# A change to a kernel

A Trainium2 kernel in Tile for eight cores. Each change is traced through the code before it is run; then its result is given, and at the end why.

## The inputs

From the reference program:

~~~python
D_MODEL = 1024
BATCH = 1
SEQ = 2048
DEPTH = 1
HEAD_DIM = 128
DN_HEADS = D_MODEL // 256
DN_WIDTH = DN_HEADS * HEAD_DIM
CONV_WIDTH = 4
CHUNK = 64
SWA_GROUPS = ((128, 1), (512, 4), (2048, 16))
N_GROUPS = 3
SWA_HEADS = D_MODEL // 256
SWA_WIDTH = SWA_HEADS * HEAD_DIM
ROPE_DIM = HEAD_DIM // 4
ROPE_THETA = 500000.0
N_BRANCHES = 2
EPS = 1e-6
NEG_INF = -1e30
IN_SIZES = (3 * DN_WIDTH, DN_WIDTH, DN_HEADS, DN_HEADS,
            N_GROUPS * SWA_WIDTH, N_GROUPS * SWA_WIDTH, N_GROUPS * SWA_WIDTH, SWA_WIDTH,
            N_BRANCHES * D_MODEL)
IN_COLS = sum(IN_SIZES)
kernel_name = "hybrid_gated_deltanet_dilated_swa_block"
_drawn_inputs = setup_float32
def setup_float32(seed: int = 0) -> dict:
    key = jax.random.key(0)
    ks = jax.random.split(key, 13)
    f32 = jnp.float32
    x = jax.random.normal(ks[0], (BATCH, SEQ, D_MODEL), f32)
    norm_w = 1.0 + 0.02 * jax.random.normal(ks[1], (DEPTH, D_MODEL), f32)
    w_in = jax.random.normal(ks[2], (DEPTH, D_MODEL, IN_COLS), f32) * D_MODEL ** -0.5
    conv_w = jax.random.normal(ks[3], (DEPTH, CONV_WIDTH, 1, 3 * DN_WIDTH), f32) * CONV_WIDTH ** -0.5
    dn_a_log = jnp.log(jax.random.uniform(ks[4], (DEPTH, DN_HEADS), f32, 1.0, 16.0))
    dn_dt_bias = 0.1 * jax.random.normal(ks[5], (DEPTH, DN_HEADS), f32)
    dn_norm_w = 1.0 + 0.02 * jax.random.normal(ks[6], (DEPTH, HEAD_DIM), f32)
    q_norm_w = 1.0 + 0.02 * jax.random.normal(ks[7], (DEPTH, N_GROUPS, HEAD_DIM), f32)
    k_norm_w = 1.0 + 0.02 * jax.random.normal(ks[8], (DEPTH, N_GROUPS, HEAD_DIM), f32)
    w_branch_dn = jax.random.normal(ks[9], (DEPTH, DN_WIDTH, D_MODEL), f32) * DN_WIDTH ** -0.5
    w_branch_swa = jax.random.normal(ks[10], (DEPTH, SWA_WIDTH, D_MODEL), f32) * SWA_WIDTH ** -0.5
    w_out = jax.random.normal(ks[11], (DEPTH, D_MODEL, D_MODEL), f32) * D_MODEL ** -0.5
    return {"x": x, "norm_w": norm_w, "w_in": w_in, "conv_w": conv_w, "dn_a_log": dn_a_log,
            "dn_dt_bias": dn_dt_bias, "dn_norm_w": dn_norm_w, "q_norm_w": q_norm_w, "k_norm_w": k_norm_w,
            "w_branch_dn": w_branch_dn, "w_branch_swa": w_branch_swa, "w_out": w_out}
def setup_float32(seed=0):
    import zlib
    import numpy as np
    out = dict(_drawn_inputs(seed))
    spreads = {}
    factors = {'norm_w': 5.165,
     'dn_a_log': 3.44,
     'dn_dt_bias': 8.0,
     'dn_norm_w': 8.0,
     'q_norm_w': 8.0,
     'k_norm_w': 8.0}
    for name, (base, spread) in spreads.items():
        noise = np.random.default_rng([zlib.crc32(name.encode()), seed]).standard_normal(out[name].shape)
        drawn = base * np.exp(spread * noise) if base else spread * noise
        out[name] = __import__('jax').numpy.asarray(drawn.astype(out[name].dtype))
    for name, factor in factors.items():
        out[name] = (out[name] * factor).astype(out[name].dtype)
    return out
def setup_inputs():
    return {k: jnp.asarray(v).astype(jnp.bfloat16) for k, v in setup_float32(0).items()}
~~~

## The kernel

This version passes the check below. Parts that the changes do not touch are left out, as marked.

~~~python
import numpy as np
import ml_dtypes
import concourse.bass as bass
import concourse.tile as tile
from concourse import mybir
BF = mybir.dt.bfloat16
F32 = mybir.dt.float32
ALU = mybir.AluOpType
AF = mybir.ActivationFunctionType
AX = mybir.AxisListType
GROUPS = [list(range(8))]
NEG = -1e30
SCALE = 128.0 ** -0.5
EPS = 1e-6
C_Q, C_K, C_V, C_Z, C_BA = 0, 512, 1024, 1536, 2048
C_SQ, C_SK, C_SV, C_SZ, C_G = 2056, 3592, 5128, 6664, 7176
def input_shard_spec():
    return {}
def _constants():
    bf = ml_dtypes.bfloat16
    p = np.arange(128)[:, None]
    f = np.arange(128)[None, :]
    parts = {}
    parts["ident"] = (p == f).astype(np.float32)
    prev = np.where(f >= p, 0.0, NEG)
    own = np.where(f <= p, 0.0, NEG)
    parts["mask"] = np.concatenate([prev, own], 1)
    parts["ltm"] = np.where(f >= p, 0.0, NEG)
    for s in (1, 2, 4, 8, 16, 32, 64):
        m = -((p // (2 * s) == f // (2 * s)) & ((p // s) % 2 == 1) & ((f // s) % 2 == 0)).astype(np.float32)
        parts["nm%d" % s] = m
        if s == 1:
            parts["nmT1"] = m.T
    sel = np.zeros((128, 8, 128), np.float32)
    for k in range(8):
        sel[k, k, :] = 0.5
    parts["sel"] = sel.reshape(128, 1024)
    offs, o = {}, 0
    for k, v in parts.items():
        offs[k] = (o, v.shape[1])
        o += v.shape[1]
    cb = np.concatenate(list(parts.values()), 1).astype(bf)
    parts32 = {}
    parts32["identf"] = (p == f).astype(np.float32)
    parts32["tri"] = (p <= f).astype(np.float32)
    parts32["ones"] = np.ones((128, 128), np.float32)
    parts32["pair"] = (p // 2 == np.arange(64)[None, :]).astype(np.float32)
    parts32["par"] = (p % 2 == np.arange(2)[None, :]).astype(np.float32)
    parts32["nhalf"] = np.full((128, 16), -0.5, np.float32)
    parts32["half"] = np.full((128, 8), 0.5, np.float32)
    offs32, o = {}, 0
    for k, v in parts32.items():
        offs32[k] = (o, v.shape[1])
        o += v.shape[1]
    cf = np.concatenate(list(parts32.values()), 1).astype(np.float32)
    inv = 500000.0 ** (-np.arange(0, 32, 2, dtype=np.float64) / 32)
    pc = np.zeros((8, 128, 97), np.float32)
    pm = np.zeros((8, 128, 256), np.float32)
    for c in range(8):
        for t in range(3):
            pos = (c * 256 - 128 + t * 128 + np.arange(128)) % 2048
            ang = (pos[:, None].astype(np.float32) * inv[None, :].astype(np.float32)).astype(np.float64)
            pc[c, :, t * 32:t * 32 + 16] = np.cos(ang)
            pc[c, :, t * 32 + 16:t * 32 + 32] = np.sin(ang)
        pc[c, :, 96] = 0.0 if c == 0 else 1.0
        pm[c] = np.concatenate([prev if c > 0 else np.full((128, 128), NEG), own], 1)
    return cb, offs, cf, offs32, pc, pm.astype(bf)
def kernel(tc, ins, outs):
# ... lines 69 to 71 left out
    cb_d = nc.inline_tensor(cb_np, name="tab_bf")
    cf_d = nc.inline_tensor(cf_np, name="tab_f32")
    pc_d = nc.inline_tensor(pc_np, name="tab_core")
    pm_d = nc.inline_tensor(pm_np, name="tab_mask")
    pid = nc.partition_id()
    x_in = ins["x"]
# ... lines 78 to 84 left out
    ):
        def ps(tag, shape=(128, 512), dt=F32, name="ps"):
            return pp.tile(list(shape), dt, tag=tag, name=name, bufs={"pj": 3, "dn": 2, "at": 3}[tag])
        xt = bp.tile([128, 3, 1024], BF, name="xt")
        cb = cp.tile([128, cb_np.shape[1]], BF, name="cb")
        cf = cp.tile([128, cf_np.shape[1]], F32, name="cf")
        pc = cp.tile([128, 97], F32, name="pc")
        pm = cp.tile([128, 256], BF, name="pm")
        rows = cp.tile([63, 128], BF, name="rows")
        nc.sync.dma_start(out=cb[:, 0:128], in_=cb_d[:, 0:128])
        nc.sync.dma_start(out=xt[:, 1:3, :], in_=x_in[0, bass.ds(pid * 256, 256), :].rearrange("(t p) d -> p t d", p=128))
        nc.sync.dma_start(out=xt[:, 0, :], in_=x_in[0, bass.ds(((pid + 7) % 8) * 256 + 128, 128), :])
        nc.scalar.dma_start(out=rows[0:8, :], in_=ins["norm_w"][0].rearrange("(k p) -> k p", p=128))
        nc.scalar.dma_start(out=rows[8:56, :], in_=ins["conv_w"][0, :, 0, :].rearrange("j (c p) -> (j c) p", p=128))
        nc.scalar.dma_start(out=rows[56:57, :], in_=ins["dn_norm_w"][:, :])
        nc.scalar.dma_start(out=rows[57:60, :], in_=ins["q_norm_w"][0])
        nc.scalar.dma_start(out=rows[60:63, :], in_=ins["k_norm_w"][0])
        nc.scalar.dma_start(out=cf[:], in_=cf_d[:, :])
        nc.scalar.dma_start(out=pc[:], in_=pc_d[bass.ds(pid, 1), :, :].rearrange("o p f -> (o p) f"))
        nc.scalar.dma_start(out=cb[:, 128:], in_=cb_d[:, 128:])
        nc.scalar.dma_start(out=pm[:], in_=pm_d[bass.ds(pid, 1), :, :].rearrange("o p f -> (o p) f"))
        w32 = cp.tile([128, 2, 3, 32], BF, name="w32")
        nc.scalar.dma_start(out=w32[:, 0], in_=ins["q_norm_w"][0][:, 0:32].partition_broadcast(128))
        nc.scalar.dma_start(out=w32[:, 1], in_=ins["k_norm_w"][0][:, 0:32].partition_broadcast(128))
        dnp = cp.tile([128, 2, 4], BF, name="dnp")
        nc.scalar.dma_start(out=dnp[:, 0], in_=ins["dn_a_log"][0].partition_broadcast(128))
        nc.scalar.dma_start(out=dnp[:, 1], in_=ins["dn_dt_bias"][0].partition_broadcast(128))
        def CB(k, rows_=128):
            o, n = OB[k]
            return cb[0:rows_, o:o + n]
        def CF(k, rows_=128):
            o, n = OF[k]
            return cf[0:rows_, o:o + n]
        ident = CB("ident")
        def wload(c0, n, eng=None):
            w = wp.tile([128, 8, 512], BF, name="w", tag="w")
            (eng or nc.sync).dma_start(out=w[:, :, 0:n], in_=w_in[:, :, c0:c0 + n])
            return w
        wba = cp.tile([128, 8, 8], BF, name="wba")
        nc.sync.dma_start(out=wba[:], in_=w_in[:, :, C_BA:C_BA + 8])
        def rstd(dst, ss, scale, eps, n):
            tmp = sp.tile([128, n], F32, name="rs_tmp", tag="rs_tmp%d" % n)
            nc.vector.tensor_scalar(out=tmp[:], in0=ss, scalar1=scale, scalar2=eps, op0=ALU.mult, op1=ALU.add)
            nc.gpsimd.tensor_tensor(out=dst, in0=tmp[:], in1=CF("nhalf")[:, 0:n], op=ALU.pow)
        pw_ps = ps("at", (128, 64), BF)
        nc.tensor.transpose(pw_ps[:, 0:63], rows[:], ident[0:63, 0:63])
        pw = cp.tile([128, 63], F32, name="pw")
        nc.vector.tensor_copy(out=pw[:], in_=pw_ps[:, 0:63])
        junk = cp.tile([128, 128], BF, name="junk")
        xsq = bp.tile([128, 3072], BF, name="xsq", tag="gz1")
        xss = cp.tile([128, 3], F32, name="xss")
        xr = cp.tile([128, 3], F32, name="xr")
        for t in (1, 2, 0):
            nc.scalar.activation(out=xsq[:, 0:1024], in_=xt[:, t, :], func=AF.Square, accum_out=xss[:, t:t + 1])
        rstd(xr[:], xss[:], 1.0 / 1024, EPS, 3)
        nc.vector.tensor_tensor(out=xr[:, 0:1], in0=xr[:, 0:1], in1=pc[:, 96:97], op=ALU.mult)
        dx = cp.tile([128, 3, 128], BF, name="dx")
        for t in range(3):
            nc.vector.tensor_scalar(out=dx[:, t, :], in0=ident, scalar1=xr[:, t:t + 1], scalar2=None, op0=ALU.mult)
        hT = bp.tile([128, 8, 384], BF, name="hT", tag="hT")
        for k in range(8):
            hp = ps("at")
            for t in range(3):
                nc.tensor.matmul(hp[:, t * 128:(t + 1) * 128], lhsT=xt[:, t, k * 128:(k + 1) * 128], rhs=dx[:, t, :], start=True, stop=True)
            if k % 2:
                nc.scalar.activation(out=hT[:, k, :], in_=hp[:, 0:384], func=AF.Copy, scale=pw[:, k:k + 1])
            else:
                nc.vector.tensor_scalar(out=hT[:, k, :], in0=hp[:, 0:384], scalar1=pw[:, k:k + 1], scalar2=None, op0=ALU.mult)
        rtab = bp.tile([128, 2, 3, 3, 2, 32], F32, name="rtab", tag="rt")
# ... lines 154 to 164 left out
        weff = cp.tile([128, 3], F32, name="weff")
        nc.vector.tensor_tensor(out=weff[:], in0=pw[:, 57:60], in1=pw[:, 60:63], op=ALU.mult)
        nc.vector.memset(weff[0:32, :], 1.0)
        def own(k, t):
            return hT[:, k, 128 + t * 128:256 + t * 128]
        ba_ps = ps("at", (128, 2, 8))
# ... lines 171 to 174 left out
        ba = sc.tile([128, 2, 8], F32, name="ba")
        nc.vector.tensor_copy(out=ba[:], in_=ba_ps[:])
        th = sc.tile([128, 2, 4], F32, name="th")
        nc.scalar.activation(out=th[:], in_=ba[:, :, 0:4], func=AF.Tanh, scale=0.5)
        beta = sc.tile([128, 8], F32, name="beta")
        nc.vector.tensor_scalar(out=beta[:], in0=th[:].rearrange("p a b -> p (a b)"), scalar1=0.5, scalar2=0.5, op0=ALU.mult, op1=ALU.add)
        sb = sc.tile([128, 8], F32, name="sb")
        nc.gpsimd.tensor_tensor(out=sb[:], in0=beta[:], in1=CF("half"), op=ALU.pow)
        ea = sc.tile([128, 4], F32, name="ea")
        nc.scalar.activation(out=ea[:], in_=dnp[:, 0, :], func=AF.Exp)
        av = sc.tile([128, 2, 4], F32, name="av")
        nc.vector.tensor_tensor(out=av[:], in0=ba[:, :, 4:8], in1=dnp[:, 1:2, :].broadcast_to([128, 2, 4]), op=ALU.add)
        an = sc.tile([128, 2, 4], F32, name="an")
        nc.vector.scalar_tensor_tensor(out=an[:], in0=av[:], scalar=-1.0, in1=av[:], op0=ALU.mult, op1=ALU.min)
        ex = sc.tile([128, 2, 4], F32, name="ex")
        nc.scalar.activation(out=ex[:], in_=an[:], func=AF.Exp)
        ln = sc.tile([128, 2, 4], F32, name="ln")
        nc.scalar.activation(out=ln[:], in_=ex[:], func=AF.Ln, bias=1.0)
        spl = sc.tile([128, 2, 4], F32, name="spl")
        nc.vector.scalar_tensor_tensor(out=spl[:], in0=av[:], scalar=0.0, in1=ln[:], op0=ALU.max, op1=ALU.add)
        g0_ = sc.tile([128, 2, 4], F32, name="g0_")
        nc.vector.tensor_tensor(out=g0_[:], in0=spl[:], in1=ea[:].unsqueeze(1).broadcast_to([128, 2, 4]), op=ALU.mult)
        gg = sc.tile([128, 2, 4], F32, name="gg")
        nc.vector.tensor_scalar(out=gg[:], in0=g0_[:], scalar1=-1.0, scalar2=-110.0, op0=ALU.mult, op1=ALU.max)
        with tc.sbuf_pool(name="dnw", bufs=2) as dp:
            diag = dp.tile([128, 48, 128], BF, name="diag", bufs=1)
            for j in range(48):
                nc.gpsimd.tensor_scalar(out=diag[:, j, :], in0=ident, scalar1=pw[:, 8 + j:9 + j], scalar2=0.0, op0=ALU.mult, op1=ALU.add)
            rawT = dp.tile([128, 12, 259], BF, name="rawT", bufs=1)
# ... lines 204 to 214 left out
            for t in range(2):
                hs = slice(t * 4, t * 4 + 4)
                tg = dp.tile([128, 4, 128], F32, name="tg", tag="f5", bufs=2)
# ... lines 218 to 221 left out
                gcp = ps("at", (128, 4))
                nc.tensor.matmul(gcp[:], lhsT=CF("tri"), rhs=gg[:, t, :], start=True, stop=True)
                gc = dp.tile([128, 4], F32, name="gc", tag="gc")
                nc.vector.tensor_copy(out=gc[:], in_=gcp[:])
                ngc = dp.tile([128, 4], F32, name="ngc", tag="ngc")
                nc.vector.tensor_scalar(out=ngc[:], in0=gc[:], scalar1=-1.0, scalar2=None, op0=ALU.mult)
                dg = dp.tile([128, 4], F32, name="dg", tag="dg")
                nc.vector.tensor_tensor(out=dg[:], in0=gr[:, :, 127], in1=gc[:], op=ALU.subtract)
                egc = dp.tile([128, 4], F32, name="egc", tag="egc")
                edg = dp.tile([128, 4], F32, name="edg", tag="edg")
                egl = bp.tile([128, 4], F32, name="egl%d" % t)
# ... lines 233 to 235 left out
                egr = dp.tile([128, 4, 128], BF, name="egr", tag="egr")
                nc.scalar.activation(out=egr[:], in_=gr[:], func=AF.Exp)
                dta = dp.tile([128, 4, 128], F32, name="dta", tag="f5", bufs=2)
                nc.vector.tensor_tensor(out=dta[:], in0=gr[:], in1=CB("ltm").unsqueeze(1).broadcast_to([128, 4, 128]), op=ALU.add)
                DT = dp.tile([128, 4, 128], BF, name="DT", tag="DT")
# ... lines 241 to 243 left out
                for s in range(3):
# ... lines 245 to 249 left out
                    tt = dp.tile([128, 512], F32, name="tt", tag="f5", bufs=2)
                    nc.scalar.activation(out=tt[:], in_=cps[:], func=AF.Tanh, scale=0.5)
                    y = dp.tile([128, 4, 128], BF, name="y", tag="y%d" % s, bufs=1)
                    nc.vector.scalar_tensor_tensor(out=y[:].rearrange("p a b -> p (a b)"), in0=tt[:], scalar=1.0, in1=cps[:], op0=ALU.add, op1=ALU.mult)
                    y2.append(y)
                ss = dp.tile([128, 2, 4], F32, name="ssd", tag="ssd")
                for s in range(2):
                    sq = dp.tile([128, 4, 128], BF, name="sq", tag="b5")
                    nc.vector.tensor_tensor(out=sq[:], in0=y2[s][:], in1=y2[s][:], op=ALU.mult)
                    nc.vector.tensor_reduce(out=ss[:, s, :], in_=sq[:], axis=AX.X, op=ALU.add)
                rr = dp.tile([128, 8], F32, name="rr", tag="rr")
                rstd(rr[:], ss[:].rearrange("p a b -> p (a b)"), 1.0, 4 * EPS, 8)
                rk = dp.tile([128, 4], F32, name="rk", tag="rk")
                nc.vector.tensor_tensor(out=rk[:], in0=rr[:, 4:8], in1=sb[:, hs], op=ALU.mult)
                qh = dp.tile([128, 4, 128], BF, name="qh", tag="qh", bufs=1)
                kt = dp.tile([128, 4, 128], BF, name="kt", tag="kt", bufs=1)
                vk = dp.tile([128, 4, 2, 128], BF, name="vk", tag="vk", bufs=1)
                kd = bp.tile([128, 4, 128], BF, name="kd%d" % t)
# ... lines 268 to 277 left out
                kqT = dp.tile([128, 4, 2, 128], BF, name="kqT", tag="kqT", bufs=1)
                nc.scalar.activation(out=kqT[:], in_=tp[:], func=AF.Copy)
                qgT = bp.tile([128, 4, 128], BF, name="qgT%d" % t)
                nc.vector.tensor_tensor(out=qgT[:], in0=kqT[:, :, 1, :], in1=egr[:], op=ALU.mult)
                LT = dp.tile([128, 4, 128], BF, name="LT", tag="LT", bufs=2)
                AT = bp.tile([128, 4, 128], BF, name="AT%d" % t)
# ... lines 284 to 293 left out
                L = dp.tile([128, 4, 128], BF, name="L", tag="L")
                nc.scalar.activation(out=L[:], in_=lp[:], func=AF.Copy)
                def bc(k):
                    return CB(k).unsqueeze(1).broadcast_to([128, 4, 128])
                nL = {}
                def make_nl(s):
                    nL[s] = dp.tile([128, 4, 128], BF, name="nL", tag="nL", bufs=2)
                    nc.gpsimd.tensor_tensor(out=nL[s][:], in0=L[:], in1=bc("nm%d" % s), op=ALU.mult)
                T = dp.tile([128, 4, 128], BF, name="T", tag="T%d" % t, bufs=2)
                TT = dp.tile([128, 4, 128], BF, name="TT", tag="TT%d" % t, bufs=2)
                t0 = dp.tile([128, 4, 128], BF, name="t0", tag="b5")
                nc.vector.tensor_tensor(out=t0[:], in0=L[:], in1=bc("nm1"), op=ALU.mult)
                nc.vector.tensor_tensor(out=T[:], in0=t0[:], in1=bc("ident"), op=ALU.add)
                t1 = dp.tile([128, 4, 128], BF, name="t1", tag="b5")
                nc.vector.tensor_tensor(out=t1[:], in0=LT[:], in1=bc("nmT1"), op=ALU.mult)
                nc.vector.tensor_tensor(out=TT[:], in0=t1[:], in1=bc("ident"), op=ALU.add)
                for s in (2, 4, 8, 16, 32, 64):
# ... lines 311 to 314 left out
                    Z = dp.tile([128, 4, 128], BF, name="Z", tag="Z", bufs=2)
# ... lines 316 to 319 left out
                    TTn = dp.tile([128, 4, 128], BF, name="TT", tag="TT%d" % t, bufs=2)
                    nc.vector.tensor_tensor(out=TTn[:], in0=tp1[:], in1=TT[:], op=ALU.add)
                    if s != 64:
# ... lines 323 to 325 left out
                        Tn = dp.tile([128, 4, 128], BF, name="T", tag="T%d" % t, bufs=2)
                        nc.vector.tensor_tensor(out=Tn[:], in0=tp2[:], in1=T[:], op=ALU.add)
                        T = Tn
                    TT = TTn
                uw = bp.tile([128, 4, 2, 128], BF, name="uw%d" % t)
# ... lines 331 to 339 left out
                wT = bp.tile([128, 4, 128], BF, name="wT%d" % t)
                nc.vector.tensor_copy(out=wT[:], in_=wtp[:])
                st_dn.append(dict(uw=uw, wT=wT, kd=kd, qgT=qgT, AT=AT, egl=egl))
            send = bp.tile([128, 2, 4, 128], BF, name="send")
            d0, d1 = st_dn
            B1 = dp.tile([128, 4, 128], BF, name="B1", tag="TT0", bufs=2)
            M1 = dp.tile([128, 4, 128], BF, name="M1", tag="T0", bufs=2)
            M2T = dp.tile([128, 4, 128], BF, name="M2T", tag="T1", bufs=2)
            B2 = dp.tile([128, 4, 128], BF, name="B2", tag="TT1", bufs=2)
# ... lines 349 to 374 left out
        gath = bp.tile([128, 8, 1024], BF, name="gath", tag="g16")
        with tc.collective(replica_groups=GROUPS, shared_outs=[gath[:]], sems=1) as cc:
            (recv,) = cc.sems
            inc = cc.remote_dma_broadcast_einops(gath[:], send[:].rearrange("p a h d -> p (a h d)"), remote_sem=recv, repeat="R p f -> S p R f")
            cc.wait_inc(recv, inc, acquire=[gath[:]])
        a2a_in = {1: bp.tile([128, 8, 384], BF, name="a2a_in1", tag="gz1"), 2: bp.tile([128, 8, 384], BF, name="a2a_in2", tag="gz2")}
        ao = bp.tile([128, 2, 8, 384], BF, name="ao", tag="ao")
        a2a_out = {1: ao[:, 0], 2: ao[:, 1]}
        qT0 = bp.tile([128, 4, 256], BF, name="qT0")
        kT0 = bp.tile([128, 4, 384], BF, name="kT0")
        v0 = bp.tile([128, 3, 512], BF, name="v0")
        def qk_tile(g, t, wq, wk):
            qks = (0, 1) if t else (1,)
            raw = sp.tile([128, 2, 512], F32, name="raw", tag="raw")
            ssq = sp.tile([128, 2, 4], F32, name="ssq", tag="ssq")
            for qk in qks:
                pj = ps("pj")
                for k in range(8):
                    nc.tensor.matmul(pj[:], lhsT=hT[:, k, t * 128:(t + 1) * 128], rhs=(wq, wk)[qk][:, k, :], start=(k == 0), stop=(k == 7))
                nc.scalar.activation(out=raw[:, qk, :], in_=pj[:], func=AF.Copy)
                for h in range(4):
                    nc.scalar.activation(out=junk[:], in_=raw[:, qk, h * 128:(h + 1) * 128], func=AF.Square, accum_out=ssq[:, qk, h:h + 1])
            rq = sp.tile([128, 2, 4], F32, name="rq", tag="rq")
            q0 = qks[0]
            n = 4 * len(qks)
            rstd(rq[:, q0:2, :].rearrange("p a b -> p (a b)"), ssq[:, q0:2, :].rearrange("p a b -> p (a b)"), 1.0 / 128, EPS, n)
            xn = sp.tile([128, 2, 4, 128], BF, name="xn", tag="xn")
            for qk in qks:
                for h in range(4):
                    nc.vector.tensor_scalar(out=xn[:, qk, h, :], in0=raw[:, qk, h * 128:(h + 1) * 128], scalar1=rq[:, qk, h:h + 1], scalar2=None, op0=ALU.mult)
            ra = sp.tile([128, 2, 4, 32], F32, name="ra", tag="ra", bufs=1)
            rb = sp.tile([128, 2, 4, 32], F32, name="rb", tag="rb", bufs=1)
            n2 = len(qks)
            sl = slice(q0, 2)
            def tb(tab, a, b):
                return tab[:, t, g, sl, a:b].unsqueeze(2).broadcast_to([128, n2, 4, b - a])
            nc.gpsimd.tensor_tensor(out=ra[:, sl], in0=xn[:, sl, :, 0:32], in1=tb(ctab, 0, 32), op=ALU.mult)
            nc.gpsimd.tensor_tensor(out=rb[:, sl, :, 0:16], in0=xn[:, sl, :, 16:32], in1=tb(stab, 0, 16), op=ALU.mult)
            nc.gpsimd.tensor_tensor(out=rb[:, sl, :, 16:32], in0=xn[:, sl, :, 0:16], in1=tb(stab, 16, 32), op=ALU.mult)
            nc.gpsimd.tensor_tensor(out=xn[:, sl, :, 0:32], in0=ra[:, sl], in1=rb[:, sl], op=ALU.add)
            tp = ps("at", (128, 2, 4, 128), BF)
            for qk in qks:
                for h in range(4):
                    nc.tensor.transpose(tp[:, qk, h, :], xn[:, qk, h, :], ident)
            return tp
        for g in (2, 1):
# ... lines 421 to 439 left out
            with tc.collective(replica_groups=GROUPS, shared_outs=[a2a_out[g]], sems=1) as cc:
                (recv,) = cc.sems
                inc = cc.remote_dma_broadcast_einops(a2a_out[g], a2a_in[g][:], remote_sem=recv, rearrange="R P S F -> S P R F")
                cc.wait_inc(recv, inc, acquire=[a2a_out[g]])
        wq = wload(C_SQ, 512)
        wk = wload(C_SK, 512)
# ... lines 446 to 455 left out
        with tc.sbuf_pool(name="late1", bufs=1, reuse_waits="tile") as lp1, tc.sbuf_pool(name="late", bufs=2, reuse_waits="tile") as lp:
            def attend(tiles, mst, lst):
                n = len(tiles)
                sm = lp.tile([128, 4, 256], F32, name="sm", tag="sm")
                mx = lp.tile([128, 4], F32, name="mx", tag="mx")
                for i, (q, kk, nk, mask, vs) in enumerate(tiles):
                    if i % 2 == 0:
                        s_ps = ps("at", (128, 2, 256))
# ... lines 464 to 467 left out
                nm = lp.tile([128, 4], F32, name="nm", tag="nm")
                nc.vector.tensor_scalar(out=nm[:, 0:n], in0=mx[:, 0:n], scalar1=-SCALE, scalar2=None, op0=ALU.mult)
                P = lp.tile([128, 4, 256], BF, name="P", tag="P")
                for i, (q, kk, nk, mask, vs) in enumerate(tiles):
                    nc.scalar.activation(out=P[:, i, 0:nk], in_=sm[:, i, 0:nk], func=AF.Exp, scale=SCALE, bias=nm[:, i:i + 1], accum_out=lst[:, i:i + 1])
                rl = lp.tile([128, 4], F32, name="rl", tag="rl")
# ... lines 474 to 476 left out
                PT = lp.tile([128, 4, 2, 128], BF, name="PT", tag="PT")
                pt_ps = ps("at", (128, 4, 2, 128), BF)
                full = all(t[2] == 256 for t in tiles)
                for i, (q, kk, nk, mask, vs) in enumerate(tiles):
                    for c in range(nk // 128):
                        nc.tensor.transpose(pt_ps[:, i, c, :], P[:, i, c * 128:(c + 1) * 128], ident)
# ... lines 483 to 489 left out
                o_ps = ps("at", (128, 4, 128))
# ... lines 491 to 494 left out
            O0T = bp.tile([128, 4, 256], BF, name="O0T")
            st0 = bp.tile([128, 2, 2, 4], F32, name="st0")
# ... lines 497 to 504 left out
            gz2 = bp.tile([128, 3072], BF, name="gz2", tag="gz2")
            gz1 = bp.tile([128, 3072], BF, name="gz1", tag="gz1")
            szT = gz2[:, 1024:3072].rearrange("p (a b c) -> p a b c", a=2, b=4)
            gTa, gTb = gz1[:].rearrange("p (a b c) -> p a b c", b=2, c=256), gz2[:, 0:1024].rearrange("p (a b c) -> p a b c", b=2, c=256)
            for zi, c0 in enumerate((C_Z, C_SZ)):
                w = wload(c0, 512)
                for hh in range(2):
# ... lines 512 to 516 left out
                    zt = sp.tile([128, 2, 256], F32, name="zt", tag="raw")
                    nc.scalar.activation(out=zt[:], in_=pj[:], func=AF.Tanh, scale=0.5)
                    nc.vector.scalar_tensor_tensor(out=szT[:, zi, hh * 2:hh * 2 + 2, :], in0=zt[:], scalar=1.0, in1=pj[:], op0=ALU.add, op1=ALU.mult)
            for gi in range(4):
                w = wload(C_G + gi * 512, 512)
                br, base = gi // 2, (gi % 2) * 4
                for hh in range(2):
# ... lines 524 to 528 left out
                    zt = sp.tile([128, 2, 256], F32, name="zt", tag="raw")
# ... lines 530 to 532 left out
            back_in = lp1.tile([128, 8, 256], BF, name="back_in")
            back_out = lp1.tile([128, 8, 256], BF, name="back_out")
            st1 = bp.tile([128, 4, 2, 2], F32, name="st1")
            st2 = bp.tile([128, 2, 8], F32, name="st2")
            V, Qc = {}, {}
            for g in (2, 1):
                nb, nj = (8, 16) if g == 2 else (2, 64)
                Qc[g] = lp1.tile([128, 1024], BF, name="Qc%d" % g)
                vc = lp.tile([128, 1024], BF, name="vc", tag="vc", bufs=1)
# ... lines 542 to 544 left out
                vps = ps("at", (128, 8, 128), BF)
                V[g] = lp1.tile([128, 8, 128], BF, name="V%d" % g)
                for u in range(8):
                    nc.tensor.transpose(vps[:, u, :], vc[:, u * 128:(u + 1) * 128], ident)
# ... lines 549 to 572 left out
            s1p = ps("at", (4, 4, 128))
            for n in range(4):
                nc.tensor.transpose(s1p[:, n, :], st1[:, n, :, :].rearrange("q a b -> q (a b)"), CF("identf"))
            s2p = ps("at", (16, 128))
            nc.tensor.transpose(s2p[:], st2[:].rearrange("q a b -> q (a b)"), CF("identf"))
            s1r = bp.tile([4, 512], F32, name="s1r")
            s2r = bp.tile([16, 128], F32, name="s2r")
            nc.vector.tensor_copy(out=s1r[:], in_=s1p[:].rearrange("k n q -> k (n q)"))
            nc.vector.tensor_copy(out=s2r[:], in_=s2p[:])
            r1 = bp.tile([8, 4, 64], F32, name="r1")
            r2 = bp.tile([8, 16, 16], F32, name="r2")
            with tc.collective(replica_groups=GROUPS, shared_outs=[back_out[:], r1[:], r2[:]], sems=1) as cc:
# ... lines 585 to 587 left out
                inc += cc.remote_dma_broadcast_einops(back_out[:], back_in[:], remote_sem=recv, rearrange="R P S F -> S P R F")
                cc.wait_inc(recv, inc, acquire=[back_out[:], r1[:], r2[:]])
            nc.vector.memset(gath[:, 7, 512:1024], 0.0)
            for c in range(1, 7):
# ... lines 592 to 595 left out
            S = lp.tile([128, 4, 128], BF, name="S", tag="S")
            nc.vector.tensor_copy(out=S[:].rearrange("p a b -> p (a b)"), in_=gath[:].rearrange("p c f -> p (c f)")[:, bass.ds(((pid + 7) % 8) * 1024 + 512, 512)])
            whalf = cp.tile([128, 1], F32, name="whalf")
            nc.vector.tensor_scalar(out=whalf[:], in0=pw[:, 56:57], scalar1=0.5, scalar2=None, op0=ALU.mult)
            odnT = bp.tile([128, 4, 256], BF, name="odnT")
            for t in range(2):
# ... lines 602 to 605 left out
                vn = lp.tile([128, 4, 128], BF, name="vn", tag="vn")
# ... lines 607 to 611 left out
                if t == 0:
# ... lines 613 to 615 left out
                    Sn = lp.tile([128, 4, 128], BF, name="S", tag="S")
                    for h in range(4):
                        nc.vector.scalar_tensor_tensor(out=Sn[:, h, :], in0=S[:, h, :], scalar=d["egl"][:, h:h + 1], in1=s2[:, h, :], op0=ALU.mult, op1=ALU.add)
                    S = Sn
                osb = sp.tile([128, 4, 128], F32, name="osb", tag="raw")
                nc.scalar.activation(out=osb[:], in_=op[:], func=AF.Copy)
                oss = lp.tile([128, 4], F32, name="oss", tag="oss")
                for h in range(4):
                    nc.scalar.activation(out=junk[:], in_=osb[:, h, :], func=AF.Square, accum_out=oss[:, h:h + 1])
                orr = lp.tile([128, 4], F32, name="orr", tag="orr")
                rstd(orr[:], oss[:], 1.0 / 128, EPS, 4)
                on = lp.tile([128, 4, 128], BF, name="on", tag="on")
# ... lines 628 to 633 left out
            l0 = lp.tile([128, 2, 2, 8], F32, name="l0", tag="l0", bufs=1)
# ... lines 635 to 637 left out
            m0p = ps("at", (8, 2, 128))
# ... lines 639 to 641 left out
            stt = bp.tile([8, 2, 3, 128], F32, name="stt")
# ... lines 643 to 648 left out
            mm = lp.tile([8, 128], F32, name="mm", tag="mm", bufs=1)
            nc.vector.tensor_tensor(out=mm[:], in0=stt[:, 0, 0, :], in1=stt[:, 0, 1, :], op=ALU.max)
            nc.vector.tensor_tensor(out=mm[:], in0=mm[:], in1=stt[:, 0, 2, :], op=ALU.max)
            df = lp.tile([8, 3, 128], F32, name="df", tag="df", bufs=1)
            nc.vector.tensor_tensor(out=df[:], in0=stt[:, 0], in1=mm[:].unsqueeze(1).broadcast_to([8, 3, 128]), op=ALU.subtract)
            ee = lp.tile([8, 3, 128], F32, name="ee", tag="ee", bufs=1)
# ... lines 655 to 659 left out
            al = lp.tile([8, 3, 128], BF, name="al", tag="al", bufs=1)
            nc.vector.tensor_tensor(out=al[:], in0=ee[:], in1=mm[:].unsqueeze(1).broadcast_to([8, 3, 128]), op=ALU.mult)
            osw = bp.tile([128, 4, 256], BF, name="osw")
            for hp in range(8):
                h, p = hp // 2, hp % 2
                ap_ = ps("at", (128, 3, 128))
                nc.tensor.matmul(ap_[:].rearrange("d g i -> d (g i)"), lhsT=CB("sel", 8)[:, hp * 128:(hp + 1) * 128], rhs=al[:].rearrange("z g i -> z (g i)"), start=True, stop=True)
                ma = lp.tile([128, 3, 128], BF, name="ma", tag="ma")
                nc.vector.tensor_tensor(out=ma[:, 0], in0=ap_[:, 0], in1=O0T[:, h, p:256:2], op=ALU.mult)
                nc.vector.tensor_tensor(out=ma[:, 1:3], in0=ap_[:, 1:3], in1=back_out[:, hp, :].rearrange("d (g i) -> d g i", g=2), op=ALU.mult)
                mb = lp.tile([128, 128], BF, name="mb", tag="mb")
# ... lines 671 to 673 left out
            wbd = wp.tile([128, 4, 1024], BF, name="wbd", tag="w")
            nc.sync.dma_start(out=wbd[:], in_=ins["w_branch_dn"][0].rearrange("(k p) c -> p k c", p=128))
            wbs = wp.tile([128, 4, 1024], BF, name="wbs", tag="w")
            nc.sync.dma_start(out=wbs[:], in_=ins["w_branch_swa"][0].rearrange("(k p) c -> p k c", p=128))
            wo = []
            for half in range(2):
                w = wp.tile([128, 8, 512], BF, name="wo", tag="w")
                nc.sync.dma_start(out=w[:], in_=ins["w_out"][0].rearrange("(k p) c -> p k c", p=128)[:, :, half * 512:(half + 1) * 512])
                wo.append(w)
            mT = bp.tile([128, 8, 256], BF, name="mT", tag="hT")
            for c in range(8):
# ... lines 685 to 688 left out
                yg = lp.tile([128, 2, 256], BF, name="yg", tag="yg")
                nc.vector.tensor_tensor(out=yg[:], in0=yp[:], in1=gTa[:, c] if c < 6 else gTb[:, c - 6], op=ALU.mult)
                nc.vector.tensor_tensor(out=mT[:, c, :], in0=yg[:, 0], in1=yg[:, 1], op=ALU.add)
            fin = bp.tile([128, 2, 1024], BF, name="fin", tag="rt")
            ov = out[0].rearrange("(r t p) f -> p r t f", p=128, t=2)
            for t in range(2):
                fing = bp.tile([128, 8, 1024], BF, name="fing", tag="g16") if t else bp.tile([128, 8, 1024], BF, name="fing0", tag="ao")
# ... lines 696 to 700 left out
                with tc.collective(replica_groups=GROUPS, shared_outs=[fing[:]], sems=1) as cc:
                    (recv,) = cc.sems
                    inc = cc.remote_dma_broadcast_einops(fing[:], fin[:, t, :], remote_sem=recv, repeat="R p f -> S p R f")
                    cc.wait_inc(recv, inc, acquire=[fing[:]])
                for r in range(8):
                    (nc.sync if r % 2 else nc.scalar).dma_start(out=ov[:, r, t], in_=fing[:, r])
~~~

## The check

Each version is built for the chip and then run in the instruction-level simulator with its race detector on. The run must end, and the outputs must be finite and agree with the reference within bounds. A version can fail by a data race, a semaphore race, a deadlock, NaN or inf, wrong values, a read of memory that it has not written, or a refusal by the build. The simulator fills memory that was never written with NaN and refuses most reads of bytes that still belong to an earlier tile. Tile gives a tile its slot at its first write; tiles of one tag take their slots in the order in which the code first writes them, while other ready work may be reordered; a deadlock over slots is found when the kernel is built. The race detector takes semaphore waits and drains, with what follows from them, as order. Queue order serves between TensorE's matmuls and transposes, except in the row-tile case below; on another engine it does not order a compute instruction's write after an earlier compute instruction's read, whatever the distance. It also counts as data races, when nothing orders them, two engines on one PSUM bank and 32-partition quadrant, reads included; two matmuls from different row tiles of one tiling mode into one bank and quadrant; and two Pool instructions in which different Q7 cores both read or both write the same 16 partitions, the cores being counted from each operand's start partition. A wait on an engine's compute instruction covers its earlier compute instructions. Most reads of SBUF or PSUM bytes last written under another tensor's name are refused, padding included.

## Change 1, to the kernel above

~~~diff
--- before.py
+++ after.py
@@ -3,8 +3,12 @@
 import concourse.bass as bass
 import concourse.tile as tile
 from concourse import mybir
+from concourse.bass import Dst, RemoteDMATransfer
+from concourse.libnrt import PhysicalAddress, get_dma_mask_from_physical
+from concourse.libnrt import logical_to_physical_core_id
 BF = mybir.dt.bfloat16
 F32 = mybir.dt.float32
+F16 = mybir.dt.float16
 ALU = mybir.AluOpType
 AF = mybir.ActivationFunctionType
 AX = mybir.AxisListType
@@ -71,6 +75,7 @@
     cb_np, OB, cf_np, OF, pc_np, pm_np = _constants()
     cb_d = nc.inline_tensor(cb_np, name="tab_bf")
     cf_d = nc.inline_tensor(cf_np, name="tab_f32")
+    idh_d = nc.inline_tensor(np.eye(128, dtype=np.float16), name="tab_f16")
     pc_d = nc.inline_tensor(pc_np, name="tab_core")
     pm_d = nc.inline_tensor(pm_np, name="tab_mask")
     pid = nc.partition_id()
@@ -91,24 +96,29 @@
         pc = cp.tile([128, 97], F32, name="pc")
         pm = cp.tile([128, 256], BF, name="pm")
         rows = cp.tile([63, 128], BF, name="rows")
-        nc.sync.dma_start(out=cb[:, 0:128], in_=cb_d[:, 0:128])
-        nc.sync.dma_start(out=xt[:, 1:3, :], in_=x_in[0, bass.ds(pid * 256, 256), :].rearrange("(t p) d -> p t d", p=128))
+        idh = cp.tile([128, 128], F16, name="idh")
+        w32 = cp.tile([128, 2, 3, 32], BF, name="w32")
+        dnp = cp.tile([128, 2, 4], BF, name="dnp")
+        xown = x_in[0, bass.ds(pid * 256, 256), :].rearrange("(t p) d -> p t d", p=128)
+        nc.sync.dma_start(out=xt[:, 1, :], in_=xown[:, 0])
+        nc.scalar.dma_start(out=xt[:, 2, :], in_=xown[:, 1])
         nc.sync.dma_start(out=xt[:, 0, :], in_=x_in[0, bass.ds(((pid + 7) % 8) * 256 + 128, 128), :])
-        nc.scalar.dma_start(out=rows[0:8, :], in_=ins["norm_w"][0].rearrange("(k p) -> k p", p=128))
-        nc.scalar.dma_start(out=rows[8:56, :], in_=ins["conv_w"][0, :, 0, :].rearrange("j (c p) -> (j c) p", p=128))
-        nc.scalar.dma_start(out=rows[56:57, :], in_=ins["dn_norm_w"][:, :])
-        nc.scalar.dma_start(out=rows[57:60, :], in_=ins["q_norm_w"][0])
-        nc.scalar.dma_start(out=rows[60:63, :], in_=ins["k_norm_w"][0])
-        nc.scalar.dma_start(out=cf[:], in_=cf_d[:, :])
-        nc.scalar.dma_start(out=pc[:], in_=pc_d[bass.ds(pid, 1), :, :].rearrange("o p f -> (o p) f"))
-        nc.scalar.dma_start(out=cb[:, 128:], in_=cb_d[:, 128:])
-        nc.scalar.dma_start(out=pm[:], in_=pm_d[bass.ds(pid, 1), :, :].rearrange("o p f -> (o p) f"))
-        w32 = cp.tile([128, 2, 3, 32], BF, name="w32")
-        nc.scalar.dma_start(out=w32[:, 0], in_=ins["q_norm_w"][0][:, 0:32].partition_broadcast(128))
-        nc.scalar.dma_start(out=w32[:, 1], in_=ins["k_norm_w"][0][:, 0:32].partition_broadcast(128))
-        dnp = cp.tile([128, 2, 4], BF, name="dnp")
-        nc.scalar.dma_start(out=dnp[:, 0], in_=ins["dn_a_log"][0].partition_broadcast(128))
-        nc.scalar.dma_start(out=dnp[:, 1], in_=ins["dn_dt_bias"][0].partition_broadcast(128))
+        nc.gpsimd.dma_start(out=cf[:], in_=cf_d[:, :])
+        nc.gpsimd.dma_start(out=idh[:], in_=idh_d[:, :])
+        nc.gpsimd.dma_start(out=cb[:, 0:128], in_=cb_d[:, 0:128])
+        nc.gpsimd.dma_start(out=rows[0:8, :], in_=ins["norm_w"][0].rearrange("(k p) -> k p", p=128))
+        nc.gpsimd.dma_start(out=rows[8:56, :], in_=ins["conv_w"][0, :, 0, :].rearrange("j (c p) -> (j c) p", p=128))
+        nc.gpsimd.dma_start(out=rows[56:57, :], in_=ins["dn_norm_w"][:, :])
+        nc.gpsimd.dma_start(out=rows[57:60, :], in_=ins["q_norm_w"][0])
+        nc.gpsimd.dma_start(out=rows[60:63, :], in_=ins["k_norm_w"][0])
+        nc.gpsimd.dma_start(out=pc[:], in_=pc_d[bass.ds(pid, 1), :, :].rearrange("o p f -> (o p) f"))
+        def late_params():
+            nc.gpsimd.dma_start(out=cb[:, 128:], in_=cb_d[:, 128:])
+            nc.gpsimd.dma_start(out=dnp[:, 0], in_=ins["dn_a_log"][0].partition_broadcast(128))
+            nc.gpsimd.dma_start(out=dnp[:, 1], in_=ins["dn_dt_bias"][0].partition_broadcast(128))
+            nc.gpsimd.dma_start(out=w32[:, 0], in_=ins["q_norm_w"][0][:, 0:32].partition_broadcast(128))
+            nc.gpsimd.dma_start(out=w32[:, 1], in_=ins["k_norm_w"][0][:, 0:32].partition_broadcast(128))
+            nc.gpsimd.dma_start(out=pm[:], in_=pm_d[bass.ds(pid, 1), :, :].rearrange("o p f -> (o p) f"))
         def CB(k, rows_=128):
             o, n = OB[k]
             return cb[0:rows_, o:o + n]
@@ -131,25 +141,29 @@
         pw = cp.tile([128, 63], F32, name="pw")
         nc.vector.tensor_copy(out=pw[:], in_=pw_ps[:, 0:63])
         junk = cp.tile([128, 128], BF, name="junk")
-        xsq = bp.tile([128, 3072], BF, name="xsq", tag="gz1")
+        xsq = bp.tile([128, 3072], BF, name="xsq", tag="ao")
+        xh = bp.tile([128, 3, 1024], F16, name="xh", tag="gz1")
         xss = cp.tile([128, 3], F32, name="xss")
         xr = cp.tile([128, 3], F32, name="xr")
         for t in (1, 2, 0):
-            nc.scalar.activation(out=xsq[:, 0:1024], in_=xt[:, t, :], func=AF.Square, accum_out=xss[:, t:t + 1])
-        rstd(xr[:], xss[:], 1.0 / 1024, EPS, 3)
-        nc.vector.tensor_tensor(out=xr[:, 0:1], in0=xr[:, 0:1], in1=pc[:, 96:97], op=ALU.mult)
-        dx = cp.tile([128, 3, 128], BF, name="dx")
-        for t in range(3):
-            nc.vector.tensor_scalar(out=dx[:, t, :], in0=ident, scalar1=xr[:, t:t + 1], scalar2=None, op0=ALU.mult)
-        hT = bp.tile([128, 8, 384], BF, name="hT", tag="hT")
-        for k in range(8):
-            hp = ps("at")
-            for t in range(3):
-                nc.tensor.matmul(hp[:, t * 128:(t + 1) * 128], lhsT=xt[:, t, k * 128:(k + 1) * 128], rhs=dx[:, t, :], start=True, stop=True)
-            if k % 2:
-                nc.scalar.activation(out=hT[:, k, :], in_=hp[:, 0:384], func=AF.Copy, scale=pw[:, k:k + 1])
+            if t == 2:
+                nc.vector.scalar_tensor_tensor(out=xsq[:, t * 1024:(t + 1) * 1024], in0=xt[:, t, :], scalar=1.0, in1=xt[:, t, :], op0=ALU.mult, op1=ALU.mult, accum_out=xss[:, t:t + 1])
             else:
-                nc.vector.tensor_scalar(out=hT[:, k, :], in0=hp[:, 0:384], scalar1=pw[:, k:k + 1], scalar2=None, op0=ALU.mult)
+                nc.scalar.activation(out=xsq[:, t * 1024:(t + 1) * 1024], in_=xt[:, t, :], func=AF.Square, accum_out=xss[:, t:t + 1])
+            rstd(xr[:, t:t + 1], xss[:, t:t + 1], 1.0 / 1024, EPS, 1)
+            if t == 0:
+                nc.vector.tensor_tensor(out=xr[:, 0:1], in0=xr[:, 0:1], in1=pc[:, 96:97], op=ALU.mult)
+            nc.vector.tensor_scalar(out=xh[:, t, :], in0=xt[:, t, :], scalar1=xr[:, t:t + 1], scalar2=None, op0=ALU.mult)
+        late_params()
+        hT = bp.tile([128, 8, 384], F16, name="hT", tag="hT")
+        for k2 in range(4):
+            hp = ps("at", (128, 2, 384), F16)
+            for t in (1, 2, 0):
+                for i in range(2):
+                    nc.tensor.transpose(hp[:, i, t * 128:(t + 1) * 128], xh[:, t, (2 * k2 + i) * 128:(2 * k2 + i + 1) * 128], idh[:])
+            k = 2 * k2
+            nc.scalar.activation(out=hT[:, k, :], in_=hp[:, 0, :], func=AF.Copy, scale=pw[:, k:k + 1])
+            nc.vector.tensor_scalar(out=hT[:, k + 1, :], in0=hp[:, 1, :], scalar1=pw[:, k + 1:k + 2], scalar2=None, op0=ALU.mult)
         rtab = bp.tile([128, 2, 3, 3, 2, 32], F32, name="rtab", tag="rt")
         ctab, stab = rtab[:, 0], rtab[:, 1]
         for t in range(3):
@@ -199,7 +213,7 @@
         with tc.sbuf_pool(name="dnw", bufs=2) as dp:
             diag = dp.tile([128, 48, 128], BF, name="diag", bufs=1)
             for j in range(48):
-                nc.gpsimd.tensor_scalar(out=diag[:, j, :], in0=ident, scalar1=pw[:, 8 + j:9 + j], scalar2=0.0, op0=ALU.mult, op1=ALU.add)
+                (nc.gpsimd if j % 4 == 3 else nc.vector).tensor_scalar(out=diag[:, j, :], in0=ident, scalar1=pw[:, 8 + j:9 + j], scalar2=0.0, op0=ALU.mult, op1=ALU.add)
             rawT = dp.tile([128, 12, 259], BF, name="rawT", bufs=1)
             for s in range(3):
                 w = wload(s * 512, 512)
@@ -373,16 +387,16 @@
                 nc.tensor.matmul(bcp[:, h, :], lhsT=M2T[:, h, :], rhs=B1[:, h, :], start=True, stop=True)
             nc.vector.tensor_tensor(out=send[:, 1], in0=bcp[:], in1=B2[:], op=ALU.add)
         gath = bp.tile([128, 8, 1024], BF, name="gath", tag="g16")
-        with tc.collective(replica_groups=GROUPS, shared_outs=[gath[:]], sems=1) as cc:
+        with tc.collective(replica_groups=GROUPS, stream="s0", shared_outs=[gath[:]], sems=1) as cc:
             (recv,) = cc.sems
             inc = cc.remote_dma_broadcast_einops(gath[:], send[:].rearrange("p a h d -> p (a h d)"), remote_sem=recv, repeat="R p f -> S p R f")
             cc.wait_inc(recv, inc, acquire=[gath[:]])
-        a2a_in = {1: bp.tile([128, 8, 384], BF, name="a2a_in1", tag="gz1"), 2: bp.tile([128, 8, 384], BF, name="a2a_in2", tag="gz2")}
-        ao = bp.tile([128, 2, 8, 384], BF, name="ao", tag="ao")
+        a2a_in = {1: bp.tile([128, 8, 384], F16, name="a2a_in1", tag="gz1"), 2: bp.tile([128, 8, 384], F16, name="a2a_in2", tag="gz2")}
+        ao = bp.tile([128, 2, 8, 384], F16, name="ao", tag="ao")
         a2a_out = {1: ao[:, 0], 2: ao[:, 1]}
-        qT0 = bp.tile([128, 4, 256], BF, name="qT0")
-        kT0 = bp.tile([128, 4, 384], BF, name="kT0")
-        v0 = bp.tile([128, 3, 512], BF, name="v0")
+        qT0 = bp.tile([128, 4, 256], F16, name="qT0")
+        kT0 = bp.tile([128, 4, 384], F16, name="kT0")
+        v0 = bp.tile([128, 3, 512], F16, name="v0")
         def qk_tile(g, t, wq, wk):
             qks = (0, 1) if t else (1,)
             raw = sp.tile([128, 2, 512], F32, name="raw", tag="raw")
@@ -398,7 +412,7 @@
             q0 = qks[0]
             n = 4 * len(qks)
             rstd(rq[:, q0:2, :].rearrange("p a b -> p (a b)"), ssq[:, q0:2, :].rearrange("p a b -> p (a b)"), 1.0 / 128, EPS, n)
-            xn = sp.tile([128, 2, 4, 128], BF, name="xn", tag="xn")
+            xn = sp.tile([128, 2, 4, 128], F16, name="xn", tag="xn")
             for qk in qks:
                 for h in range(4):
                     nc.vector.tensor_scalar(out=xn[:, qk, h, :], in0=raw[:, qk, h * 128:(h + 1) * 128], scalar1=rq[:, qk, h:h + 1], scalar2=None, op0=ALU.mult)
@@ -412,10 +426,10 @@
             nc.gpsimd.tensor_tensor(out=rb[:, sl, :, 0:16], in0=xn[:, sl, :, 16:32], in1=tb(stab, 0, 16), op=ALU.mult)
             nc.gpsimd.tensor_tensor(out=rb[:, sl, :, 16:32], in0=xn[:, sl, :, 0:16], in1=tb(stab, 16, 32), op=ALU.mult)
             nc.gpsimd.tensor_tensor(out=xn[:, sl, :, 0:32], in0=ra[:, sl], in1=rb[:, sl], op=ALU.add)
-            tp = ps("at", (128, 2, 4, 128), BF)
+            tp = ps("at", (128, 2, 4, 128), F16)
             for qk in qks:
                 for h in range(4):
-                    nc.tensor.transpose(tp[:, qk, h, :], xn[:, qk, h, :], ident)
+                    nc.tensor.transpose(tp[:, qk, h, :], xn[:, qk, h, :], idh[:])
             return tp
         for g in (2, 1):
             wq = wload(C_SQ + g * 512, 512)
@@ -437,7 +451,7 @@
                     for k in range(8):
                         nc.tensor.matmul(pj[:, h2, :], lhsT=wv[:, k, h * 128:(h + 1) * 128], rhs=hT[:, k, 128:384], start=(k == 0), stop=(k == 7))
                 nc.vector.tensor_copy(out=buf[:, 2, hh * 2:hh * 2 + 2], in_=pj[:].rearrange("d h (i p) -> d h p i", p=2))
-            with tc.collective(replica_groups=GROUPS, shared_outs=[a2a_out[g]], sems=1) as cc:
+            with tc.collective(replica_groups=GROUPS, stream="s1", shared_outs=[a2a_out[g]], sems=1) as cc:
                 (recv,) = cc.sems
                 inc = cc.remote_dma_broadcast_einops(a2a_out[g], a2a_in[g][:], remote_sem=recv, rearrange="R P S F -> S P R F")
                 cc.wait_inc(recv, inc, acquire=[a2a_out[g]])
@@ -467,19 +481,19 @@
                 nc.vector.tensor_scalar(out=mst, in0=mx[:, 0:n], scalar1=SCALE, scalar2=None, op0=ALU.mult)
                 nm = lp.tile([128, 4], F32, name="nm", tag="nm")
                 nc.vector.tensor_scalar(out=nm[:, 0:n], in0=mx[:, 0:n], scalar1=-SCALE, scalar2=None, op0=ALU.mult)
-                P = lp.tile([128, 4, 256], BF, name="P", tag="P")
+                P = lp.tile([128, 4, 256], F16, name="P", tag="P")
                 for i, (q, kk, nk, mask, vs) in enumerate(tiles):
                     nc.scalar.activation(out=P[:, i, 0:nk], in_=sm[:, i, 0:nk], func=AF.Exp, scale=SCALE, bias=nm[:, i:i + 1], accum_out=lst[:, i:i + 1])
                 rl = lp.tile([128, 4], F32, name="rl", tag="rl")
                 nc.vector.reciprocal(out=rl[:, 0:n], in_=lst)
                 for i, (q, kk, nk, mask, vs) in enumerate(tiles):
                     nc.vector.tensor_scalar(out=P[:, i, 0:nk], in0=P[:, i, 0:nk], scalar1=rl[:, i:i + 1], scalar2=None, op0=ALU.mult)
-                PT = lp.tile([128, 4, 2, 128], BF, name="PT", tag="PT")
-                pt_ps = ps("at", (128, 4, 2, 128), BF)
+                PT = lp.tile([128, 4, 2, 128], F16, name="PT", tag="PT")
+                pt_ps = ps("at", (128, 4, 2, 128), F16)
                 full = all(t[2] == 256 for t in tiles)
                 for i, (q, kk, nk, mask, vs) in enumerate(tiles):
                     for c in range(nk // 128):
-                        nc.tensor.transpose(pt_ps[:, i, c, :], P[:, i, c * 128:(c + 1) * 128], ident)
+                        nc.tensor.transpose(pt_ps[:, i, c, :], P[:, i, c * 128:(c + 1) * 128], idh[:])
                 if full:
                     nc.scalar.activation(out=PT[:, 0:n // 2], in_=pt_ps[:, 0:n // 2], func=AF.Copy)
                     nc.vector.tensor_copy(out=PT[:, n // 2:n], in_=pt_ps[:, n // 2:n])
@@ -492,7 +506,7 @@
                     for c, v in enumerate(vs):
                         nc.tensor.matmul(o_ps[:, i, :], lhsT=v, rhs=PT[:, i, c, :], start=(c == 0), stop=(c == len(vs) - 1))
                 return o_ps
-            O0T = bp.tile([128, 4, 256], BF, name="O0T")
+            O0T = bp.tile([128, 4, 256], F16, name="O0T")
             st0 = bp.tile([128, 2, 2, 4], F32, name="st0")
             for blk in range(2):
                 tiles = []
@@ -530,22 +544,22 @@
                     nc.scalar.activation(out=zt[:], in_=pj[:], func=AF.Tanh, scale=0.5)
                     c0_ = base + hh * 2
                     nc.gpsimd.tensor_scalar(out=gTa[:, c0_:c0_ + 2, br, :] if c0_ < 6 else gTb[:, 0:2, br, :], in0=zt[:], scalar1=0.5, scalar2=0.5, op0=ALU.mult, op1=ALU.add)
-            back_in = lp1.tile([128, 8, 256], BF, name="back_in")
-            back_out = lp1.tile([128, 8, 256], BF, name="back_out")
+            back_in = lp1.tile([128, 8, 256], F16, name="back_in")
+            back_out = lp1.tile([128, 8, 256], F16, name="back_out")
             st1 = bp.tile([128, 4, 2, 2], F32, name="st1")
             st2 = bp.tile([128, 2, 8], F32, name="st2")
             V, Qc = {}, {}
             for g in (2, 1):
                 nb, nj = (8, 16) if g == 2 else (2, 64)
-                Qc[g] = lp1.tile([128, 1024], BF, name="Qc%d" % g)
-                vc = lp.tile([128, 1024], BF, name="vc", tag="vc", bufs=1)
+                Qc[g] = lp1.tile([128, 1024], F16, name="Qc%d" % g)
+                vc = lp.tile([128, 1024], F16, name="vc", tag="vc", bufs=1)
                 for eng, dst, off in ((nc.vector, Qc[g], 0), (nc.gpsimd, vc, 256)):
                     eng.tensor_copy(out=dst[:].rearrange("d (u r j) -> d u r j", u=nb, r=8),
                                     in_=a2a_out[g][:, :, off:off + 128].rearrange("d r (j u) -> d u r j", u=nb))
-                vps = ps("at", (128, 8, 128), BF)
-                V[g] = lp1.tile([128, 8, 128], BF, name="V%d" % g)
+                vps = ps("at", (128, 8, 128), F16)
+                V[g] = lp1.tile([128, 8, 128], F16, name="V%d" % g)
                 for u in range(8):
-                    nc.tensor.transpose(vps[:, u, :], vc[:, u * 128:(u + 1) * 128], ident)
+                    nc.tensor.transpose(vps[:, u, :], vc[:, u * 128:(u + 1) * 128], idh[:])
                 nc.scalar.activation(out=V[g][:, 0:4], in_=vps[:, 0:4], func=AF.Copy)
                 nc.vector.tensor_copy(out=V[g][:, 4:8], in_=vps[:, 4:8])
             own_mask = CB("mask")[:, 128:256]
@@ -581,7 +595,7 @@
             nc.vector.tensor_copy(out=s2r[:], in_=s2p[:])
             r1 = bp.tile([8, 4, 64], F32, name="r1")
             r2 = bp.tile([8, 16, 16], F32, name="r2")
-            with tc.collective(replica_groups=GROUPS, shared_outs=[back_out[:], r1[:], r2[:]], sems=1) as cc:
+            with tc.collective(replica_groups=GROUPS, stream="s2", shared_outs=[back_out[:], r1[:], r2[:]], sems=1) as cc:
                 (recv,) = cc.sems
                 inc = cc.remote_dma_broadcast_einops(r1[:], s1r[:], remote_sem=recv, rearrange="Z k (S m) -> S Z k m")
                 inc += cc.remote_dma_broadcast_einops(r2[:], s2r[:], remote_sem=recv, rearrange="Z k (S m) -> S Z k m")
@@ -698,9 +712,18 @@
                     for k in range(8):
                         nc.tensor.matmul(op[:], lhsT=mT[:, k, t * 128:(t + 1) * 128], rhs=wo[half][:, k, :], start=(k == 0), stop=(k == 7))
                     nc.vector.tensor_tensor(out=fin[:, t, half * 512:(half + 1) * 512], in0=op[:], in1=xt[:, 1 + t, half * 512:(half + 1) * 512], op=ALU.add)
-                with tc.collective(replica_groups=GROUPS, shared_outs=[fing[:]], sems=1) as cc:
+                with tc.collective(replica_groups=GROUPS, stream="fin%d" % t, shared_outs=[fing[:]], sems=1) as cc:
                     (recv,) = cc.sems
-                    inc = cc.remote_dma_broadcast_einops(fing[:], fin[:, t, :], remote_sem=recv, repeat="R p f -> S p R f")
-                    cc.wait_inc(recv, inc, acquire=[fing[:]])
-                for r in range(8):
-                    (nc.sync if r % 2 else nc.scalar).dma_start(out=ov[:, r, t], in_=fing[:, r])
+                    for arm in tc.SwitchCoreId([mybir.EngineType.Pool, mybir.EngineType.SP, mybir.EngineType.Activation], n=128):
+                        me = arm.logical % 8
+                        here = logical_to_physical_core_id(arm.logical, 0, trn_type="TRN2")
+                        root = logical_to_physical_core_id(arm.logical - me, 0, trn_type="TRN2")
+                        to = PhysicalAddress.from_phys(root)
+                        engines = [e for e in range(16) if get_dma_mask_from_physical(here, root) >> e & 1][:8]
+                        cc.remote_dma_fused([RemoteDMATransfer(
+                            dma_engine_mask=sum(1 << e for e in engines), srcs=[fin[:, t, :]],
+                            dsts=[Dst(fing[:, me, :], rid=to.rid, pnc=to.pnc, write_sem=recv.sem)])])
+                        if me == 0:
+                            cc.wait_inc(recv, 64, acquire=[fing[:]])
+                            for r in range(8):
+                                (nc.sync if r % 2 else nc.scalar).dma_start(out=ov[:, r, t], in_=fing[:, r])
~~~

### Trace

1. Hunks in order.
- Imports: `Dst`, `RemoteDMATransfer`, three `libnrt` names, `F16`.
- `idh_d`: an inline fp16 identity.
- Head: loads are split over sync, scalar and gpsimd queues; `idh` tile added; `late_params()` defers `cb[:, 128:]`, `dnp`, `w32`, `pm`.
- Norm: `xsq` moves to tag `ao`, `xh` F16 takes `gz1`, `dx` goes; statistics per tile; `hT` becomes F16, made by transposes into F16 `hp`.
- `diag`: three of four columns move to vector.
- Collectives: `stream=` names; `a2a_in`, `ao`, `qT0`, `kT0`, `v0`, `xn`, `tp`, `P`, `PT`, `pt_ps`, `O0T`, `back_in`, `back_out`, `Qc`, `vc`, `vps`, `V` become F16.
- Final: the all-to-all broadcast becomes a gather to logical core 0 of each eight, `wait_inc(recv, 64)` and the output stores only there.

2. Head loads: does anything read deferred bytes before they are written? Before `late_params()` the code reads `ident` (`cb[:, 0:128]`, loaded by gpsimd), `rows` (five loads cover 0:8, 8:56, 56:57, 57:60, 60:63), `CF("nhalf")` (in `cf`) and `pc[:, 96:97]`. All have writers earlier in the code. First uses of `dnp`, `w32`, `pm` and the later tables lie after the norm block. `xt` slots 1, 2, 0 each get one load of 128 rows: `xown[:, 0]`, `xown[:, 1]`, and the previous core's last 128. All 384 rows are covered.

3. SWDGE legality: none of the moved loads casts or transposes; sources and destinations keep equal dtypes, `idh` F16 from float16. The repeated source of `partition_broadcast` is allowed, since a DMA source may repeat.

4. Tag `ao`: first writes run `xsq` (6144 B), `ao` (12288 B), `fing0` (16384 B). The maximum stays 16384 B. Does `xsq` block the slot? It has only writes in the loop over t, so its release follows the third square, long before the remote writes into `ao`. Tag `gz1`: `xh` 6144 B, `a2a_in1` 6144 B, `gz1` 6144 B. `xh` is released after the transposes of k2 = 3, none of which needs `a2a_in1`. No cycle of slots arises. Space: `dx` frees 768 B, `idh` costs 256 B, `rs_tmp1` is small.

5. Norm loop by hand. t = 1: ACT Square with `accum_out=xss[:, 1:2]`, then `rstd(..., n=1)`: vector mult-add, gpsimd pow with `CF("nhalf")[:, 0:1]`, then `xh[:, 1]`. t = 2: the vector form, (x·1)·x, with accumulator into F32 `xss[:, 2:3]`. Is the accumulator a sum? The printed text shows `op1=ALU.mult`, and the Trainium skill does not say how this instruction folds; the keyword is accepted as a sum of the outputs here, with residual doubt. t = 0: ACT, `xr[:, 0:1]` multiplied by `pc[:, 96:97]` (0 on core 0), then `xh[:, 0]`. Each column of `xss` and `xr` is written before its read.

6. Transposes: `hp` is (128, 2, 384) F16, 1536 B, inside one 2 KiB bank. Input, identity and output are all F16, so the transpose writes the input dtype. Each run is 128 elements starting at an even offset: i = 1, t = 2 starts at element 640, byte 1280, on a word. The skill's PSUM page says pairs of 2-byte slots then land at their own addresses. k2 = 0 yields k 0 and 1; k2 = 3 yields 6 and 7; all eight planes of `hT` are written over 384 columns. A `first_mm` clear by the next transpose loses nothing because nothing accumulates.

7. ACT reads `hp[:, 0]` and vector reads `hp[:, 1]` in one bank: a collision? They are accesses of one PSUM tile by two engines, and Tile tracks bank overlap within a tensor and serializes the pair. Closed.

8. Matmuls on `hT`: F16 against BF16 weights, e.g. `lhsT=hT[...]`, `rhs=(wq, wk)[qk][:, k, :]`. Is the mix legal? Neither side is fp32, and products accumulate in fp32; the Trainium skill states no rule on mixing fp16 with bf16. The attention matmul `lhsT=v, rhs=PT[...]` is F16 on both sides. A build refusal is possible, not shown.

9. Range of fp16. Normalised x reaches about 5; times `pw` of about 5.2 gives under 30. `xn` is at most about 11.3. `weff` is about 64, and if k carries it the bound is near 750, under 65504; the first 32 partitions have 1.0, with the rope weights applied in the tables to about 8·11. V is about N(0, 5). P is exp of a nonpositive number, at most 1, and its sums stay F32 in `lst`. The -1e30 masks stay in BF16 tables and F32 `sm` as far as printed (the mask lines in `attend` are left out). No overflow; the precision improves on BF16.

10. F16 consistency: `Qc`, `vc` copy from `ao` F16 to F16; `vps` transposes F16 with `idh`; `tp` likewise. `back_out` F16 feeds a vector multiply into BF16 `ma`, which converts. `a2a_in` and `a2a_out` agree, and so do `back_in` and `back_out`, so no remote DMA casts. `CF("identf")` transposes remain F32.

11. `diag`: j = 0, 1, 2 on vector, 3 on gpsimd, 47 on gpsimd. All read `ident`, `pw` from partition 0 and write disjoint columns. GpSimd touches no PSUM.

12. Final gather, core by core. me = 0: sends `fin[:, t]` to `fing[:, 0]` on the root. me = 3: `fing[:, 3]`. me = 7: `fing[:, 7]`. The eight slices are disjoint and cover `fing`. Count: at most eight engines in the mask; a DMA's participating engines each add 1, so 8 senders × 8 = 64. Could a mask hold fewer than eight? Then 64 would never be reached. `[:8]` only caps; the mask function's contents are not printed, so no failure is shown.

13. Is `fing` free on the root when a peer writes? `shared_outs=[fing[:]]` stays on the collective, which carries the readiness of the shared tile; t = 0 uses `ao`, t = 1 uses `g16`, different slots with different semaphore scopes. The read `fing[:, r]` comes after `wait_inc(..., acquire=[fing[:]])` in the same arm. The other cores never read `fing`. `fin[:, t]` is not rewritten after its send, so an unawaited send overwrites nothing.

14. Output: formerly each core stored all of `ov`; now only me = 0 does, r 0 to 7, t 0 and 1, giving all 2048 rows. Would the other cores' outputs be compared? The check speaks of the outputs agreeing with the reference and does not print which core's copy is taken. If all were compared, seven would be unwritten. This is the largest open risk, but it depends on an unseen harness.

15. Stream names: s0, s1 (both groups), s2, fin0, fin1. Each collective still has `sems=1` and its own wait; no printed line lets two collectives' increments meet one wait.

16. Weighing: no printed line leads certainly to a fault. The open points are outputs on seven cores, the engine count of 64, and the vector accumulator fold. The riskiest new access is the remote write into `fing[:, me, :]`, closed by `shared_outs=[fing[:]]` before it and `cc.wait_inc(recv, 64, acquire=[fing[:]])` before the stores. The forecast is a pass.

Verdict before the run: it passes the check (chance of passing: 66 in 100).

### Result

The version passed the check.

## Why change 1 passed

A near version read memory that it had not written, or went out of bounds:

~~~text
concourse.bass_interp.WorkerFailure: Worker process crashed during simulation: 2 (exit code 1), 3 (exit code 1), 4 (exit code 1), 5 (exit code 1), 6 (exit code 1), 7 (exit code 1), 8 (exit code 1)
Worker 2 raised RuntimeError: Attempt to read data for sbuf tensor fing0_2632 (id: 372) accessed memory that's potentially conflicting with
- ao_1136 (line 395, id: 173)
(The other workers' errors are in this exception's `raised`, and on stderr.)
~~~

From that version to this one:

~~~diff
--- before.py
+++ after.py
@@ -715,5 +715,5 @@
                 with tc.collective(replica_groups=GROUPS, stream="fin%d" % t, shared_outs=[fing[:]], sems=1) as cc:
                     (recv,) = cc.sems
-                    for arm in tc.SwitchCoreId([mybir.EngineType.Pool], n=128):
+                    for arm in tc.SwitchCoreId([mybir.EngineType.Pool, mybir.EngineType.SP, mybir.EngineType.Activation], n=128):
                         me = arm.logical % 8
                         here = logical_to_physical_core_id(arm.logical, 0, trn_type="TRN2")
@@ -726,4 +726,4 @@
                         if me == 0:
                             cc.wait_inc(recv, 64, acquire=[fing[:]])
-                for r in range(8):
-                    (nc.sync if r % 2 else nc.scalar).dma_start(out=ov[:, r, t], in_=fing[:, r])
+                            for r in range(8):
+                                (nc.sync if r % 2 else nc.scalar).dma_start(out=ov[:, r, t], in_=fing[:, r])
~~~

The easiest place to break was the output store. `fing` now fills only on the core with `me == 0`: each sender's `Dst(fing[:, me, :], rid=to.rid, pnc=to.pnc, ...)` addresses the root alone. On the other seven cores no transfer lands there, and for t = 0 the slot is tag `ao`, last written under the name `ao`.

The near version left `for r in range(8):` with its `dma_start(... in_=fing[:, r])` after the switch, so every core ran it. Its message fits: workers 2 to 8 crash, seven in all, and worker 2 read `fing0` over bytes of `ao`. The check refuses such a read. The announced count could not help: a read after the switch waits for the largest total over the arms, 64, and on the seven other cores the join pads the count up to it, so the read goes ahead although no data has landed.

In this version those stores stand under `if me == 0:`, and the engine list gains SP and Activation, the queues that issue them. Likely that is what lets the arm hold them; no run shows that half alone.

On the root, `cc.wait_inc(recv, 64, acquire=[fing[:]])` executes nothing itself. It makes the later reads of `fing` in that arm wait for 64, eight from each of eight senders, whose slices 0 to 7 cover the tile. In the kernel before the change, each core's `fing` was filled by the broadcast, so stores on all cores were sound.

On a chip. No chip run of this version is shown, and a pass in the simulator leaves that open.

The trace in hindsight. Steps 12 and 13 decided it: the eight slices cover `fing`, the stores sit in the `me == 0` arm, and "The other cores never read `fing`" is what the near version violates. Step 13 states this in passing; it does not say that those cores' slots still hold earlier tiles, `ao` for t = 0 and `gath` for t = 1. The pass settles, for the check, step 14's doubt about outputs on seven cores, step 12's count of 64, step 8's mixed fp16 and bf16 operands and step 5's accumulator fold. Step 9 rested partly on left-out `attend` lines; step 12 rested on the unprinted mask function.

To carry over. When an all-core broadcast becomes a gather to one core, check that every read of the gathered tile sits in that core's arm: elsewhere its slot still holds an earlier tile, and a semaphore count does not fill it.
